# A change to a kernel

A Trainium2 kernel in Tile for eight cores. Each change is traced through the code before it is run; then its result is given, and at the end why.

## The inputs

From the reference program:

~~~python
D_MODEL = 1024
BATCH = 1
SEQ = 256
DEPTH = 1
HEAD_DIM = 64
MOBA_HEADS = 8
SB_HEADS = 8
MOBA_WIDTH = MOBA_HEADS * HEAD_DIM
SB_WIDTH = SB_HEADS * HEAD_DIM
MOBA_BLOCK = 256
MOBA_TOPK = 3
MOBA_Q_CHUNK = 16
SB_Q_BLOCK = 128
MEM_TOKENS = 256
X_HEADS = 4
X_HEAD_DIM = 128
X_WIDTH = X_HEADS * X_HEAD_DIM
D_FF = 4 * D_MODEL
IN_COLS = 3 * MOBA_WIDTH + 3 * SB_WIDTH + 2 * D_MODEL
RMS_EPS = 1e-6
NEG = -1e30
kernel_name = "hybrid_moba_stickbreak_gated_block"
_drawn_inputs = setup_float32
def setup_float32(seed: int = 0) -> dict:
    key = jax.random.key(0)
    ks = jax.random.split(key, 20)
    def w(k, shape, fan_in):
        return jax.random.normal(k, shape, jnp.float32) * (fan_in ** -0.5)
    def gain(k, shape):
        return 1.0 + 0.02 * jax.random.normal(k, shape, jnp.float32)
    L = DEPTH
    return {
        "x": jax.random.normal(ks[0], (BATCH, SEQ, D_MODEL), jnp.float32),
        "mem": jax.random.normal(ks[1], (BATCH, MEM_TOKENS, D_MODEL), jnp.float32),
        "g_mix": gain(ks[2], (L, D_MODEL)),
        "w_in": w(ks[3], (L, D_MODEL, IN_COLS), D_MODEL),
        "w_br_moba": w(ks[4], (L, MOBA_WIDTH, D_MODEL), MOBA_WIDTH),
        "w_br_sb": w(ks[5], (L, SB_WIDTH, D_MODEL), SB_WIDTH),
        "w_out": w(ks[6], (L, D_MODEL, D_MODEL), D_MODEL),
        "g_cross": gain(ks[7], (L, D_MODEL)),
        "g_mem": gain(ks[8], (L, D_MODEL)),
        "w_xq": w(ks[9], (L, D_MODEL, X_WIDTH), D_MODEL),
        "w_xkv": w(ks[10], (L, D_MODEL, 2 * X_WIDTH), D_MODEL),
        "w_xo": w(ks[11], (L, X_WIDTH, D_MODEL), X_WIDTH),
        "g_mlp": gain(ks[12], (L, D_MODEL)),
        "w_up": w(ks[13], (L, D_MODEL, D_FF), D_MODEL),
        "w_down": w(ks[14], (L, D_FF, D_MODEL), D_FF),
        "g_final": gain(ks[15], (D_MODEL,)),
    }
def setup_float32(seed=0):
    import zlib
    import numpy as np
    out = dict(_drawn_inputs(seed))
    spreads = {}
    factors = {'g_mix': 5.273, 'g_cross': 8.0, 'g_mem': 8.0, 'g_mlp': 9.989, 'g_final': 8.056}
    for name, (base, spread) in spreads.items():
        noise = np.random.default_rng([zlib.crc32(name.encode()), seed]).standard_normal(out[name].shape)
        drawn = base * np.exp(spread * noise) if base else spread * noise
        out[name] = __import__('jax').numpy.asarray(drawn.astype(out[name].dtype))
    for name, factor in factors.items():
        out[name] = (out[name] * factor).astype(out[name].dtype)
    return out
def setup_inputs():
    return {k: jnp.asarray(v).astype(jnp.bfloat16) for k, v in setup_float32(0).items()}
~~~

## The kernel

This version passes the check below.

~~~python
from concourse import mybir, bass
from concourse import masks
from concourse.libnrt import PhysicalAddress, get_dma_mask_from_physical, logical_to_physical_core_id
BF = mybir.dt.bfloat16
F16 = mybir.dt.float16
F32 = mybir.dt.float32
ACT = mybir.ActivationFunctionType
OP = mybir.AluOpType
AX = mybir.AxisListType
ALL8 = ("core_a", "core_b", "hbm")
GROUPS = [list(range(8))]
EPS = 1e-6
def input_shard_spec():
    return {
        "w_br_moba": (None, None, ALL8),
        "w_br_sb": (None, None, ALL8),
        "w_out": (None, ALL8, None),
        "w_xkv": (None, None, ALL8),
        "w_up": (None, None, ALL8),
        "w_down": (None, ALL8, None),
    }
def kernel(tc, ins, outs):
    nc = tc.nc
    out = outs[0]
    x_d, mem_d, w_in = ins["x"][0], ins["mem"][0], ins["w_in"][0]
    w_qkv = w_in[:, 0:3072].rearrange("(p k) (t j h c) -> p k t j h c", k=8, t=2, j=3, h=8)
    w_gate = w_in[:, 3072:5120].rearrange("(p k) (t s c) -> p k t s c", k=8, t=2, s=8)
    with tc.manual_schedule(), tc.sbuf_pool(name="sb", bufs=1) as sb, tc.psum_pool(name="ps", bufs=7) as psp, tc.psum_pool(name="pw", bufs=1) as pwp:
        def T(name, shape, dt):
            return sb.tile(shape, dt, name=name)
        def PS(name, shape, dt=F32):
            return psp.tile(shape, dt, name=name, tag="ps")
        e0 = T("e0", [128, 8, 256], F16)
        e1 = [T("e1a", [128, 8, 128], F16), T("e1b", [128, 8, 128], F16)]
        e2 = [T("e2a", [128, 8, 128], F16), T("e2b", [128, 8, 128], F16)]
        e4 = [T("e4a", [128, 8, 64], BF), T("e4b", [128, 8, 64], BF), T("e4c", [128, 8, 128], BF)]
        pieces = [(0, (0, 1, 2, 3)), (1, (0, 1, 2, 3)), (0, (4, 5, 6, 7)), (1, (4, 5, 6)), (1, (7,))]
        e5 = [T("e5" + "abcde"[n], [128, 8, 16 * len(cbs)], BF) for n, (h, cbs) in enumerate(pieces)]
        e6 = T("e6", [32, 8, 1024], BF)
        shared = [t[:] for t in [e0] + e1 + e2 + e4 + e5 + [e6]]
        with tc.collective(replica_groups=GROUPS, shared_outs=shared, sems=15) as cc:
            sem = cc.sems
            def gather(i, dst, src):
                n = cc.remote_dma_broadcast_einops(dst[:], src, remote_sem=sem[i], repeat="R p f -> S p R f")
                cc.wait_inc(sem[i], n, acquire=[dst[:]])
            def alltoall(i, dst, src):
                n = cc.remote_dma_broadcast_einops(dst[:], src, remote_sem=sem[i], rearrange="R p S f -> S p R f")
                cc.wait_inc(sem[i], n, acquire=[dst[:]])
            def after(dma, inst):
                tc.add_manual_dep(dma.ins, inst.ins.name, mybir.DependencyInfo(mybir.DependencyClass.Sync, mybir.DependencyReason.DATA))
            x_t = T("x_t", [128, 2, 1024], BF)
            xv = x_d.rearrange("(t p) d -> p t d", p=128)
            pid_s = nc.sync.partition_id()
            nc.scalar.dma_start(out=x_t[:, 0], in_=xv[:, 0])
            nc.scalar.dma_start(out=x_t[:, 1], in_=xv[:, 1])
            gmix = T("gmix", [128, 8], BF)
            nc.scalar.dma_start(out=gmix[:], in_=ins["g_mix"][0].rearrange("(p k) -> p k", k=8))
            nc.scalar.preload_act_table_set("natural_log_exp_and_others")
            wqk = [None, None]
            for t in (1, 0):
                wqk[t] = T("wqk%d" % t, [128, 8, 2, 64], BF)
                for j in range(2):
                    nc.sync.dma_start(out=wqk[t][:, :, j], in_=w_qkv[:, :, t, j, bass.ds(pid_s, 1), :].rearrange("p k a c -> p k (a c)"))
            wv = T("wv", [128, 8, 2, 64], BF)
            for t in (1, 0):
                nc.sync.dma_start(out=wv[:, :, t], in_=w_qkv[:, :, t, 2, bass.ds(pid_s, 1), :].rearrange("p k a c -> p k (a c)"))
            wg = T("wg", [128, 8, 2, 128], BF)
            for t in range(2):
                nc.sync.dma_start(out=wg[:, :, t], in_=w_gate[:, :, t, bass.ds(pid_s, 1), :].rearrange("p k a c -> p k (a c)"))
            mem_t = T("mem_t", [128, 2, 1024], BF)
            nc.sync.dma_start(out=mem_t[:, 0], in_=mem_d[0:128, :])
            nc.sync.dma_start(out=mem_t[:, 1], in_=mem_d[128:256, :])
            wbr = T("wbr", [128, 8, 128], BF)
            nc.sync.dma_start(out=wbr[0:64], in_=ins["w_br_moba"][0].rearrange("(s d) c -> d s c", d=64))
            nc.sync.dma_start(out=wbr[64:128], in_=ins["w_br_sb"][0].rearrange("(s d) c -> d s c", d=64))
            gmem = T("gmem", [128, 8], BF)
            nc.sync.dma_start(out=gmem[:], in_=ins["g_mem"][0].rearrange("(p k) -> p k", k=8))
            glr = T("glr", [24, 128], BF)
            nc.sync.dma_start(out=glr[0:8], in_=ins["g_cross"][0].rearrange("(k p) -> k p", p=128))
            nc.sync.dma_start(out=glr[8:16], in_=ins["g_mlp"][0].rearrange("(k p) -> k p", p=128))
            nc.sync.dma_start(out=glr[16:24], in_=ins["g_final"][0:1024].rearrange("(k p) -> k p", p=128))
            wo = T("wo", [128, 1024], BF)
            nc.sync.dma_start(out=wo[:, 0:256], in_=ins["w_out"][0][:, 0:256])
            nones = T("nones", [128, 128], BF)
            nc.vector.memset(nones[:], -1.0)
            wz = T("wz", [128, 512], BF)
            nc.vector.memset(wz[:], 0.0)
            idb = T("idb", [128, 128], BF)
            masks.make_identity(nc, idb[:])
            id2 = T("id2", [128, 2, 256], BF)
            nc.vector.memset(id2[:], 0.0)
            ones_m = T("ones_m", [128, 128], BF)
            nc.vector.memset(ones_m[:], 1.0 / 1024)
            ones_h = T("ones_h", [128, 128], F16)
            nc.vector.memset(ones_h[:], 1.0)
            epst = T("epst", [128, 1], F32)
            nc.vector.memset(epst[:], EPS)
            ngm = T("ngm", [128, 128], BF)
            nc.vector.memset(ngm[:], 0.0)
            slopes = T("slopes", [128, 8], F32)
            for h in range(8):
                nc.vector.memset(slopes[:, h:h + 1], 2.0 ** (-(h + 1)))
            nsuf = T("nsuf", [128, 128], BF)
            nc.gpsimd.affine_select(out=nsuf[:], in_=nones[:], pattern=[[-1, 128]], compare_op=OP.is_ge, fill=0.0, base=0, channel_multiplier=1)
            nc.gpsimd.affine_select(out=ngm[:], in_=ngm[:], pattern=[[1, 128]], compare_op=OP.is_gt, fill=-1e30, base=0, channel_multiplier=-1)
            ali = T("ali", [128, 384], F32)
            nc.gpsimd.iota(ali[:, 0:128], pattern=[[1, 128]], base=0, channel_multiplier=-1, allow_small_or_imprecise_dtypes=True)
            nc.gpsimd.iota(ali[:, 128:384], pattern=[[1, 256]], base=-128, channel_multiplier=-1, allow_small_or_imprecise_dtypes=True)
            nc.gpsimd.affine_select(out=ali[:, 0:128], in_=ali[:, 0:128], pattern=[[-1, 128]], compare_op=OP.is_ge, fill=-1e32, base=0, channel_multiplier=1)
            nc.gpsimd.affine_select(out=ali[:, 128:384], in_=ali[:, 128:384], pattern=[[-1, 256]], compare_op=OP.is_ge, fill=-1e32, base=128, channel_multiplier=1)
            pid_p = nc.gpsimd.partition_id()
            gmem_f = T("gmem_f", [128, 8], F32)
            slope = T("slope", [128, 1], F32)
            nc.gpsimd.tensor_copy(slope[:], slopes[:, bass.ds(pid_p, 1)])
            ali_b = T("ali_b", [128, 384], BF)
            nc.gpsimd.tensor_scalar(ali_b[:], ali[:], slope[:], None, op0=OP.mult)
            sel = T("sel", [128, 2, 32], BF)
            nc.gpsimd.tensor_copy(id2[:, 0, 0:128], idb[:])
            nc.gpsimd.tensor_copy(id2[:, 1, 128:256], idb[:])
            nc.gpsimd.tensor_copy(sel[:], id2[:].rearrange("p u (k e) -> p u k e", e=8)[:, :, :, bass.ds(pid_p, 1)].rearrange("p u k e -> p u (k e)"))
            nc.gpsimd.memset(e6[:].rearrange("p r j -> p (r j)").bitcast(F32), 0.0)
            warm = pwp.tile([128, 512], F32, name="warm", tag="pw")
            def keep_warm(n):
                for _ in range(n):
                    nc.tensor.matmul(warm[:], nones[:], wz[:], start=True, stop=True)
            keep_warm(5)
            idf = T("idf", [128, 128], F32)
            nc.vector.tensor_copy(idf[:], idb[:])
            dm16 = T("dm16", [128, 16], F32)
            nc.vector.tensor_reduce(dm16[:], idb[:].rearrange("p (c t) -> p t c", t=16), axis=AX.X, op=OP.add)
            idh = T("idh", [128, 128], F16)
            nc.vector.tensor_copy(idh[:], idb[:])
            gmix_f = T("gmix_f", [128, 8], F32)
            junk = T("junk", [128, 1024], F32)
            xss = T("xss", [128, 2], F32)
            rstd = T("rstd", [128, 2], F32)
            junk2 = T("junk2", [128, 1024], BF)
            nc.vector.scalar_tensor_tensor(junk2[:], x_t[:, 0], 1.0 / 1024, x_t[:, 0], OP.mult, OP.mult, accum_out=xss[:, 0:1])
            nc.vector.tensor_copy(gmix_f[:], gmix[:])
            nc.scalar.activation(junk[:], x_t[:, 1], ACT.Square, scale=1.0 / 32, accum_out=xss[:, 1:2])
            xg = T("xg", [128, 8, 256], F16)
            pts = [PS("pt", [128, 2, 256], BF) for _ in range(4)]
            for t in range(2):
                for k in range(8):
                    nc.tensor.transpose(pts[k // 2][:, k % 2, t * 128:t * 128 + 128], x_t[:, t, k::8], idb[:])
            def evac_x(k):
                if k >= 6:
                    nc.scalar.activation(xg[:, k], pts[k // 2][:, k % 2], ACT.Copy, scale=gmix_f[:, k:k + 1])
                else:
                    nc.vector.tensor_scalar(xg[:, k], pts[k // 2][:, k % 2], gmix_f[:, k:k + 1], None, op0=OP.mult)
            nc.scalar.activation(rstd[:], xss[:], ACT.Ln, bias=epst[:])
            nc.scalar.activation(rstd[:], rstd[:], ACT.Exp, scale=-0.5)
            for k in (0, 1, 2, 3, 6, 7):
                evac_x(k)
            for k in (4, 5):
                evac_x(k)
            keep_warm(1)
            zps = PS("zps", [128, 384])
            nc.tensor.matmul(zps[:, 0:128], idb[:], ngm[:], start=True, stop=True)
            nc.tensor.matmul(zps[:, 256:384], idb[:], ngm[:], start=False, stop=True, skip_group_check=True)
            rps = PS("rps", [128, 256])
            qkp = {}
            def qk_mm(t, ks, first):
                for k in ks:
                    nc.tensor.matmul(qkp[t][:], wqk[t][:, k].rearrange("p j c -> p (j c)"), xg[:, k], start=(first and k == ks[0]), stop=(k == 5))
            qkp[1] = PS("qkp", [128, 256])
            qk_mm(1, (0, 1, 2), True)
            for t in range(2):
                nc.tensor.matmul(rps[:, t * 128:t * 128 + 128], rstd[:, t:t + 1].to_broadcast([128, 128]), idf[:], start=True, stop=True)
            qk_mm(1, (3, 6, 7, 4, 5), False)
            rbc = T("rbc", [128, 256], F32)
            nc.scalar.copy(rbc[:], rps[:])
            qTs = [T("qTa", [128, 256], F32), T("qTb", [128, 256], F16)]
            kTs = [T("kTa", [128, 256], F32), T("kTb", [128, 256], F16)]
            for t in (1, 0):
                if t == 0:
                    qkp[t] = PS("qkp", [128, 256])
                    qk_mm(0, (0, 1, 2, 3, 6, 7, 4, 5), True)
                r0 = 64 * t
                nc.vector.scalar_tensor_tensor(qTs[t][r0:r0 + 64], qkp[t][0:64], 0.125, rbc[0:64], OP.mult, OP.mult)
                nc.vector.tensor_tensor(kTs[t][r0:r0 + 64], qkp[t][64:128], rbc[64:128], op=OP.mult)
            sps = [PS("sps", [128, 128]), PS("sps", [128, 256])]
            nc.tensor.matmul(sps[1][:], idb[:], ali_b[:, 128:384], start=True, stop=True)
            nc.tensor.matmul(sps[0][:], idb[:], ali_b[:, 0:128], start=True, stop=True)
            nc.tensor.matmul(zps[:, 0:256], kTs[1][64:128, 0:128], qTs[1][64:128, :], start=False, stop=True, skip_group_check=True)
            nc.tensor.matmul(zps[:, 256:384], kTs[1][64:128, 128:256], qTs[1][64:128, 128:256], start=False, stop=True, skip_group_check=True)
            vps = [PS("vps", [128, 128]) for _ in range(2)]
            def v_mm(t):
                for k in range(8):
                    nc.tensor.matmul(vps[t][:], xg[:, k, t * 128:t * 128 + 128], wv[:, k].rearrange("p t c -> p (t c)"), start=(k == 0), stop=(k == 7))
            v_mm(0)
            nc.tensor.matmul(sps[1][:], qTs[0][0:64, 128:256], kTs[0][0:64, :], start=False, stop=True, skip_group_check=True)
            nc.tensor.matmul(sps[0][:], qTs[0][0:64, 0:128], kTs[0][0:64, 0:128], start=False, stop=True, skip_group_check=True)
            az = T("az", [128, 384], F32)
            l_t = T("l_t", [128, 384], F16)
            r_hi = T("r_hi", [128, 384], BF)
            r_lo = T("r_lo", [128, 384], BF)
            nmx = T("nmx", [128, 2], F32)
            prc = T("prc", [128, 2], F32)
            psum_ = T("psum_", [128, 2], F32)
            p_t = T("p_t", [128, 384], F16)
            a_t = T("a_t", [128, 384], F16)
            v_t = T("v_t", [128, 2, 128], F16)
            tsl = (slice(0, 128), slice(128, 384))
            def suffix(lh, lo, rh):
                nc.tensor.matmul(zps[:, 0:384], lh[:], rh[:], start=False, stop=True, skip_group_check=True)
                nc.tensor.matmul(zps[:, 128:256], lo[:], rh[:, 256:384], start=False, stop=True, skip_group_check=True)
            def gate_mm(t, ks):
                for k in ks:
                    nc.tensor.matmul(gps[t][:], wg[:, k, t], xg[:, k], start=(k == 0), stop=(k == 7))
            r_f = T("r_f", [128, 384], F32)
            nc.scalar.activation(az[:], zps[:], ACT.Abs)
            nc.vector.tensor_scalar(r_f[:], zps[:], 0.0, None, op0=OP.max)
            nc.scalar.activation(az[:], az[:], ACT.Exp, scale=-1.0)
            nc.scalar.activation(l_t[:], az[:], ACT.Ln, bias=1.0)
            nc.vector.tensor_copy(r_hi[:], r_f[:])
            for t in (1, 0):
                nc.vector.tensor_reduce(nmx[:, t:t + 1], sps[t][:], axis=AX.X, op=OP.max, negate=True)
            nc.vector.tensor_tensor(r_lo[:], r_f[:], r_hi[:], op=OP.subtract)
            gps = [PS("gps", [128, 256]), PS("gps", [128, 256])]
            v_mm(1)
            suffix(nsuf, nones, r_hi)
            suffix(nsuf, nones, l_t)
            suffix(nsuf, nones, r_lo)
            nc.scalar.activation(v_t[:, 0], vps[0][:], ACT.Copy, scale=rstd[:, 0:1])
            for t in (1, 0):
                nc.scalar.activation(p_t[:, tsl[t]], sps[t][:], ACT.Exp, bias=nmx[:, t:t + 1], accum_out=psum_[:, t:t + 1])
                nc.vector.reciprocal(prc[:, t:t + 1], psum_[:, t:t + 1])
                nc.vector.tensor_scalar(p_t[:, tsl[t]], p_t[:, tsl[t]], prc[:, t:t + 1], None, op0=OP.mult)
            nc.scalar.activation(v_t[:, 1], vps[1][:], ACT.Copy, scale=rstd[:, 1:2])
            nc.scalar.activation(a_t[:], zps[:], ACT.Exp)
            mss = T("mss", [128, 3], F32)
            nc.scalar.activation(junk[:], mem_t[:, 0], ACT.Square, accum_out=mss[:, 0:1])
            nc.scalar.preload_act_table_set("sigmoid_and_others")
            ptp = [PS("ptp", [128, 128], F16), PS("ptp", [128, 256], F16)]
            pT = T("pT", [128, 384], F16)
            for i in range(2):
                nc.tensor.transpose(ptp[1][:, 128 * i:128 * i + 128], p_t[:, 128 + 128 * i:256 + 128 * i], idh[:])
            nc.vector.tensor_copy(pT[:, 128:384], ptp[1][:])
            gate_mm(0, range(0, 4))
            nc.tensor.transpose(ptp[0][:], p_t[:, 0:128], idh[:])
            nc.vector.tensor_copy(pT[:, 0:128], ptp[0][:])
            gate_mm(0, range(4, 6))
            gt = T("gt", [128, 2, 256], F32)
            def gate_act(t):
                nc.vector.tensor_tensor(gt[:, t], gps[t][:], rbc[:], op=OP.mult)
                nc.scalar.activation(gt[:, t], gt[:, t], ACT.Sigmoid)
            ops = [PS("ops", [128, 128]) for _ in range(2)]
            o_t = [T("o_ta", [128, 128], F16), T("o_tb", [128, 128], F16)]
            for h in range(2):
                for r0, src in ((64, a_t), (0, pT)):
                    nc.tensor.matmul(ops[h][r0:r0 + 64, :], v_t[:, 0, r0:r0 + 64], src[:, 128 * h:128 * h + 128], start=True, stop=(h == 0), tile_position=(0, r0))
                    if h == 1:
                        nc.tensor.matmul(ops[h][r0:r0 + 64, :], v_t[:, 1, r0:r0 + 64], src[:, 256:384], start=False, stop=True, tile_position=(0, r0))
                i_o = nc.vector.tensor_copy(o_t[h][:], ops[h][:])
                gather(1 + h, e1[h], o_t[h][:])
            nc.gpsimd.tensor_copy(gmem_f[:], gmem[:])
            after(nc.sync.dma_start(out=wo[:, 256:1024], in_=ins["w_out"][0][:, 256:1024]), i_o)
            wxkv = T("wxkv", [128, 8, 128], BF)
            nc.sync.dma_start(out=wxkv[:], in_=ins["w_xkv"][0].rearrange("(p k) c -> p k c", k=8))
            wxq = T("wxq", [128, 8, 512], BF)
            wxq_d = ins["w_xq"][0].rearrange("(k p) c -> p k c", p=128)
            for ks in (slice(0, 2), slice(2, 4), slice(4, 6)):
                nc.sync.dma_start(out=wxq[:, ks], in_=wxq_d[:, ks])
            mrs = T("mrs", [128, 2], F32)
            mg = T("mg", [128, 8, 256], F16)
            mps = [None] * 4
            gate_mm(0, range(6, 8))
            def mem_sq(h):
                hs = slice(512 * h, 512 * h + 512)
                nc.vector.scalar_tensor_tensor(junk2[:, hs], mem_t[:, 1, hs], 1.0, mem_t[:, 1, hs], OP.mult, OP.mult, accum_out=mss[:, 1 + h:2 + h])
            gate_act(0)
            mem_sq(0)
            gate_mm(1, range(8))
            def mem_tr(i):
                if i == 0:
                    mps[i] = pwp.tile([128, 2, 256], BF, name="mps_w", tag="pw")
                else:
                    mps[i] = PS("mps", [128, 2, 256], BF)
                for k in range(2):
                    for u in range(2):
                        nc.tensor.transpose(mps[i][:, k, u * 128:u * 128 + 128], mem_t[:, u, 2 * i + k::8], idb[:])
            mem_tr(0)
            glp = PS("glp", [128, 24], BF)
            nc.tensor.transpose(glp[:], glr[:], idb[0:24, 0:24])
            gl = T("gl", [128, 24], BF)
            def evac_mem(k, eng):
                if eng is nc.vector:
                    nc.vector.tensor_scalar(mg[:, k], mps[k // 2][:, k % 2], gmem_f[:, k:k + 1], None, op0=OP.mult)
                else:
                    nc.scalar.activation(mg[:, k], mps[k // 2][:, k % 2], ACT.Copy, scale=gmem_f[:, k:k + 1])
            gate_act(1)
            nc.scalar.preload_act_table_set("natural_log_exp_and_others")
            nc.vector.tensor_copy(gl[:], glp[:])
            mem_sq(1)
            nc.vector.tensor_tensor(mss[:, 1:2], mss[:, 1:2], mss[:, 2:3], op=OP.add)
            nc.scalar.activation(mrs[:], mss[:, 0:2], ACT.Ln, scale=1.0 / 1024, bias=epst[:])
            nc.scalar.activation(mrs[:], mrs[:], ACT.Exp, scale=-0.5)
            mrs_h = T("mrs_h", [128, 2], F16)
            mrs_l = T("mrs_l", [128, 2], F16)
            m0 = T("m0", [128, 256], F16)
            m1 = T("m1", [128, 256], F16)
            m_t = T("m_t", [128, 256], F16)
            for h in range(2):
                yps = [PS("yps", [128, 128]) for t in range(2)]
                for s in range(8):
                    for t in range(2):
                        nc.tensor.matmul(yps[t][:], wbr[64 * t:64 * t + 64, s], e1[h][64 * t:64 * t + 64, s], start=(s == 0), stop=(s == 7), tile_position=(64 * t, 0))
                ts = slice(128 * h, 128 * h + 128)
                nc.vector.tensor_tensor(m0[:, ts], yps[0][:], gt[:, 0, ts], op=OP.mult)
                nc.vector.tensor_tensor(m1[:, ts], yps[1][:], gt[:, 1, ts], op=OP.mult)
                nc.vector.tensor_tensor(m_t[:, ts], m0[:, ts], m1[:, ts], op=OP.add)
            mem_tr(1)
            nc.vector.tensor_copy(mrs_h[:], mrs[:])
            nc.vector.tensor_tensor(mrs_l[:], mrs[:], mrs_h[:], op=OP.subtract)
            evac_mem(0, nc.vector)
            xp = [T("xpa", [128, 8, 4, 32], F16), T("xpb", [128, 8, 4, 32], F16)]
            wps = {}
            for h in range(2):
                for j in range(2):
                    wps[h, j] = PS("wp_", [128, 4, 128])
                    for c in range(4):
                        cb = 4 * j + c
                        nc.tensor.matmul(wps[h, j][:, c], wo[:, 128 * cb:128 * cb + 128], m_t[:, 128 * h:128 * h + 128], start=True, stop=True)
            def evac_w(copy, h, j):
                return copy(xp[j][:, :, :, 16 * h:16 * h + 16].rearrange("p s c t -> p c s t"), wps[h, j][:].rearrange("p c (t s) -> p c s t", s=8))
            for h in range(2):
                evac_w(nc.scalar.copy, h, 0)
                i_xp = evac_w(nc.vector.tensor_copy, h, 1)
            for j in range(2):
                alltoall(3 + j, e2[j], xp[j][:].rearrange("p s c t -> p s (c t)"))
            mem_tr(2)
            mem_tr(3)
            for k in (3, 2, 4, 5):
                evac_mem(k, nc.scalar)
            for k in (1, 6, 7):
                evac_mem(k, nc.vector)
            kvps = PS("kvps", [128, 256])
            def kv_mm(ks):
                for k in ks:
                    nc.tensor.matmul(kvps[:], wxkv[:, k], mg[:, k], start=(k == 0), stop=(k == 5))
            mrp = PS("mrp", [128, 256])
            for u in range(2):
                for v, m in enumerate((mrs_h, mrs_l)):
                    nc.tensor.matmul(mrp[:, u * 128:u * 128 + 128], m[:, u:u + 1].to_broadcast([128, 128]), idh[:], start=(v == 0), stop=(v == 1))
            mrbc = T("mrbc", [128, 256], F32)
            nc.scalar.copy(mrbc[:], mrp[:])
            after(nc.sync.dma_start(out=wxq[:, 6:8], in_=wxq_d[:, 6:8]), i_xp)
            xt = [PS("xta", [128, 4, 32]), PS("xtb", [128, 4, 32])]
            x1g = T("x1g", [128, 8, 32], F16)
            sq = T("sq", [128, 8, 32], BF)
            for h in range(2):
                for c in range(4):
                    cb = 4 * h + c
                    for u in range(2):
                        nc.tensor.matmul(xt[h][:, c], x_t[:, u, 128 * cb:128 * cb + 128], sel[:, u], start=(c == 0 and u == 0), stop=True, skip_group_check=True)
            kv_mm((0, 3, 1, 2, 4, 6, 7, 5))
            kv_t = T("kv_t", [128, 256], F16)
            def x1_half(h):
                for r in range(8):
                    nc.tensor.matmul(xt[h][:].rearrange("p c t -> p (c t)"), idh[:], e2[h][:, r], start=False, stop=True, skip_group_check=True)
                hs = slice(4 * h, 4 * h + 4)
                if h == 1:
                    nc.scalar.activation(sq[:, hs], xt[h][:], ACT.Square)
                nc.vector.tensor_tensor(x1g[:, hs], xt[h][:], gl[:, hs].unsqueeze(2).to_broadcast([128, 4, 32]), op=OP.mult)
                if h == 0:
                    nc.scalar.activation(sq[:, hs], xt[h][:], ACT.Square)
            i_kv = nc.vector.tensor_tensor(kv_t[:], kvps[:], mrbc[:], op=OP.mult)
            gather(0, e0, kv_t[:])
            x1_half(0)
            x1_half(1)
            wxo = T("wxo", [128, 4, 1024], BF)
            wxo_d = ins["w_xo"][0].rearrange("(k p) c -> p k c", p=128)
            for i in range(4):
                d = nc.sync.dma_start(out=wxo[:, :, 256 * i:256 * i + 256], in_=wxo_d[:, :, 256 * i:256 * i + 256])
                if i == 0:
                    after(d, i_kv)
            wup = T("wup", [128, 8, 512], BF)
            wup_d = ins["w_up"][0].rearrange("(k p) c -> p k c", p=128)
            for ks in (slice(0, 2), slice(4, 5)):
                nc.sync.dma_start(out=wup[:, ks], in_=wup_d[:, ks])
            q2p = PS("q2p", [128, 4, 32])
            def q2_mm(ks):
                for k in ks:
                    for h in range(4):
                        nc.tensor.matmul(q2p[:, h], wxq[:, k, 128 * h:128 * h + 128], x1g[:, k], start=(k == 0 and h == 0), stop=(k == 7), skip_group_check=True)
            ssp = PS("ssp", [128, 32])
            def ss_mm(ks):
                for k in ks:
                    nc.tensor.matmul(ssp[:], ones_m[:], sq[:, k], start=(k == 0), stop=(k == 7))
            q2_mm(range(0, 4))
            ss_mm(range(8))
            q2_mm(range(4, 8))
            r1 = T("r1", [128, 32], F32)
            q2T = T("q2T", [128, 4, 32], F16)
            nc.scalar.activation(r1[:], ssp[:], ACT.Ln, bias=epst[:])
            nc.scalar.activation(r1[:], r1[:], ACT.Exp, scale=-0.5)
            nc.vector.scalar_tensor_tensor(q2T[:], q2p[:], 128 ** -0.5, r1[:].unsqueeze(1).to_broadcast([128, 4, 32]), OP.mult, OP.mult)
            s2p = PS("s2p", [128, 256])
            for h in range(4):
                nc.tensor.matmul(s2p[32 * h:32 * h + 32, :], q2T[:, h], e0[:, h], start=True, stop=True, tile_position=(0, 32 * h))
            vx = T("vx", [128, 4, 2, 128], F16)
            vtp = [PS("vtp", [128, 2, 2, 128], F16) for _ in range(2)]
            for h in range(4):
                for m in range(2):
                    nc.tensor.transpose(vtp[h // 2][:, h % 2, m], e0[:, 4 + h, 128 * m:128 * m + 128], idh[:])
            nm2 = T("nm2", [128, 1], F32)
            nc.vector.tensor_reduce(nm2[:], s2p[:], axis=AX.X, op=OP.max, negate=True)
            nc.vector.tensor_copy(vx[:, 0:2], vtp[0][:])
            p2 = T("p2", [128, 256], F16)
            l2 = T("l2", [128, 1], F32)
            nc.scalar.activation(p2[:], s2p[:], ACT.Exp, bias=nm2[:], accum_out=l2[:])
            nc.scalar.copy(vx[:, 2:4], vtp[1][:])
            nc.vector.reciprocal(l2[:], l2[:])
            p2tp = PS("p2tp", [128, 2, 128], F16)
            for m in range(2):
                nc.tensor.transpose(p2tp[:, m], p2[:, 128 * m:128 * m + 128], idh[:])
            dl = T("dl", [128, 128], F16)
            nc.vector.tensor_scalar(dl[:], idh[:], l2[:], None, op0=OP.mult)
            lbp = PS("lbp", [128, 128])
            nc.tensor.matmul(lbp[:], ones_h[:], dl[:], start=True, stop=True)
            p2T = T("p2T", [128, 2, 128], F16)
            nc.vector.tensor_copy(p2T[:], p2tp[:])
            o2p = PS("o2p", [128, 4, 32])
            for h in range(4):
                for m in range(2):
                    nc.tensor.matmul(o2p[:, h], vx[:, h, m], p2T[:, m, 32 * h:32 * h + 32], start=(m == 0), stop=(m == 1))
            lb = T("lb", [128, 4, 32], F32)
            nc.scalar.copy(lb[:], lbp[:].rearrange("p (h t) -> p h t", h=4))
            o2T = T("o2T", [128, 4, 32], F16)
            nc.vector.tensor_tensor(o2T[:], o2p[:], lb[:], op=OP.mult)
            warm = pwp.tile([128, 512], F32, name="warm2", tag="pw")
            keep_warm(2)
            hblocks = [(0, 1), (4, 5), (2, 3, 6, 7)]
            h3 = [T("h3" + "abc"[n], [128, len(cbs), 32], BF) for n, cbs in enumerate(hblocks)]
            sq2 = T("sq2", [128, 8, 2, 2, 16], BF)
            i_h3 = []
            def x2_blocks(n, o, c0):
                j = c0 // 4
                for cb in (c0, c0 + 1):
                    for h in range(4):
                        nc.tensor.matmul(xt[j][:, cb % 4], wxo[:, h, 128 * cb:128 * cb + 128], o2T[:, h], start=False, stop=True, skip_group_check=True)
                i_h3.append(nc.vector.tensor_tensor(h3[n][:, o:o + 2], xt[j][:, c0 % 4:c0 % 4 + 2], gl[:, 8 + c0:10 + c0].unsqueeze(2).to_broadcast([128, 2, 32]), op=OP.mult))
            for n, cbs in enumerate(hblocks):
                for o in range(0, len(cbs), 2):
                    x2_blocks(n, o, cbs[o])
                gather((5, 6, 12)[n], e4[n], h3[n][:].rearrange("p c t -> p (c t)"))
            for j in range(2):
                nc.scalar.activation(sq2[:, 4 * j:4 * j + 4].rearrange("p c h i t -> p (c h) i t"), xt[j][:].rearrange("p c (h t) -> p (c h) t", h=2).unsqueeze(2).to_broadcast([128, 8, 2, 16]), ACT.Square)
            for k in (5, 2, 3, 6, 7):
                d = nc.sync.dma_start(out=wup[:, k], in_=wup_d[:, k])
                if k in (5, 6):
                    after(d, i_h3[0 if k == 5 else 3])
            wdn = T("wdn", [128, 4, 1024], BF)
            wdn_d = ins["w_down"][0].rearrange("(k p) c -> p k c", p=128)
            for i in range(4):
                fs, cs = slice(2 * (i % 2), 2 * (i % 2) + 2), slice(512 * (i // 2), 512 * (i // 2) + 512)
                nc.sync.dma_start(out=wdn[:, fs, cs], in_=wdn_d[:, fs, cs])
            keep_warm(1)
            ups = [PS("ups", [128, 256]) for _ in range(4)]
            u2 = T("u2", [128, 4, 256], BF)
            u_r = T("u_r", [128, 4, 256], BF)
            def up_mm(n):
                cbs = hblocks[n]
                e4v = e4[n][:].rearrange("p r (c t) -> p c r t", c=len(cbs))
                order = [(i, f) for i in range(min(2, len(cbs))) for f in range(4)] + [(i, f) for f in range(4) for i in range(2, len(cbs))]
                for i, f in order:
                        k = cbs[i]
                        nc.tensor.matmul(ups[f][:], wup[:, k, 128 * f:128 * f + 128], e4v[:, i], start=(k == 0), stop=(k == 7))
            up_mm(0)
            ss2p = PS("ss2p", [128, 32])
            for k in range(8):
                nc.tensor.matmul(ss2p[:].rearrange("p (h t) -> p h t", h=2), ones_m[:], sq2[:, k, :, 0], start=(k == 0), stop=(k == 7))
            d2 = T("d2", [128, 32], F32)
            nc.vector.tensor_scalar(d2[:], ss2p[:], EPS, None, op0=OP.add)
            x2d = T("x2d", [128, 8, 32], F32)
            x2d_h = T("x2d_h", [128, 8, 32], BF)
            x2d_l = T("x2d_l", [128, 8, 32], BF)
            for j in range(2):
                nc.vector.tensor_tensor(x2d[:, 4 * j:4 * j + 4], xt[j][:], d2[:].unsqueeze(1).to_broadcast([128, 4, 32]), op=OP.mult)
            ez = T("ez", [128, 32], F32)
            nc.vector.scalar_tensor_tensor(ez[:], d2[:], EPS, d2[:], OP.mult, OP.mult)
            nc.gpsimd.tensor_copy(x2d_h[:], x2d[:])
            nc.gpsimd.tensor_tensor(x2d_l[:], x2d[:], x2d_h[:], op=OP.subtract)
            def rows_ms(dst, sq_, cbs):
                for cb in cbs:
                    for g in range(4):
                        nc.tensor.matmul(dst[32 * g:32 * g + 32], sq_(cb).rearrange("p i t -> p (i t)"), ones_m[:, 0:1], start=(cb == 0), stop=(cb == 7), tile_position=(0, 32 * g), skip_group_check=True)
            up_mm(1)
            up_mm(2)
            for f in range(4):
                nc.scalar.activation(u_r[:, f], ups[f][:], ACT.Relu)
                nc.vector.tensor_tensor(u2[:, f], u_r[:, f], u_r[:, f], op=OP.mult)
            eb = T("eb", [128, 2], F32)
            ezd = T("ezd", [128, 2, 16], F32)
            for h in range(2):
                nc.vector.scalar_tensor_tensor(ezd[:, h], ez[:, 16 * h:16 * h + 16], 1.0, dm16[:], OP.mult, OP.mult, accum_out=eb[:, h:h + 1])
            u2v = u2[:].rearrange("p f (s h t) -> p f h s t", s=8, h=2)
            p5 = [T("p5" + "abcde"[n], [128, 8, len(cbs), 16], BF) for n, (h, cbs) in enumerate(pieces)]
            for n, (h, cbs) in enumerate(pieces):
                tiles = [cbs[i:i + 2] for i in range(0, len(cbs), 2)]
                dps = [PS("dps", [128, len(bs), 128]) for bs in tiles]
                for fs in (((0,), (1,), (2,), (3,)) if n == 0 else ((0, 1), (2, 3)) if n < 3 else ((0, 1, 2, 3),)):
                    for dp, bs in zip(dps, tiles):
                        for i, cb in enumerate(bs):
                            for f in fs:
                                nc.tensor.matmul(dp[:, i].rearrange("p (s t) -> p s t", s=8), wdn[:, f, 128 * cb:128 * cb + 128], u2v[:, f, h], start=(f == 0 and i == 0), stop=(f == 3), skip_group_check=True)
                for m, (dp, bs) in enumerate(zip(dps, tiles)):
                    dst = p5[n][:, :, 2 * m:2 * m + len(bs)].rearrange("p s b t -> p b s t")
                    (nc.vector.tensor_copy if m else nc.scalar.copy)(dst, dp[:].rearrange("p b (s t) -> p b s t", s=8))
                alltoall((7, 8, 9, 13, 14)[n], e5[n], p5[n][:].rearrange("p s b t -> p s (b t)"))
            zp = [[PS("zp", [128, 4, 16]) for q in range(2)] for h in range(2)]
            def preload(h):
                for q in range(2):
                    for v, part in enumerate((x2d_h, x2d_l)):
                        nc.tensor.matmul(zp[h][q][:], idb[:], part[:, 4 * q:4 * q + 4, 16 * h:16 * h + 16], start=(v == 0), stop=True, skip_group_check=True)
            sq3 = [T("sq3" + "ab"[h], [128, 8, 2, 16], BF) for h in range(2)]
            zg = [T("zg" + "ab"[h], [128, 8, 16], BF) for h in range(2)]
            fin = [T("fin" + "ab"[h], [128, 128], BF) for h in range(2)]
            r3 = [T("r3" + "ab"[h], [128, 1], F32) for h in range(2)]
            r3p, zr = {}, {}
            def zsum(n):
                h, cbs = pieces[n]
                q, o = cbs[0] // 4, cbs[0] % 4
                for r in range(8):
                    nc.tensor.matmul(zp[h][q][:, o:o + len(cbs)].rearrange("p c t -> p (c t)"), idb[:], e5[n][:, r], start=False, stop=True, skip_group_check=True)
            def square_gain(h, q):
                square(h, q)
                gain(h, q)
            def square(h, q):
                qs = slice(4 * q, 4 * q + 4)
                zv = zp[h][q][:].unsqueeze(2).to_broadcast([128, 4, 2, 16])
                nc.scalar.activation(sq3[h][:, qs], zv, ACT.Square)
            def gain(h, q):
                qs = slice(4 * q, 4 * q + 4)
                nc.vector.tensor_tensor(zg[h][:, qs], zp[h][q][:], gl[:, 16 + 4 * q:20 + 4 * q].unsqueeze(2).to_broadcast([128, 4, 16]), op=OP.mult)
            def sums(h, q):
                if q == 0:
                    r3p[h] = PS("r3p", [128, 1])
                rows_ms(r3p[h], lambda cb: sq3[h][:, cb], range(4 * q, 4 * q + 4))
            def to_rows(h):
                zr[h] = PS("zr", [128, 128])
                for g in range(4):
                    nc.tensor.matmul(zr[h][32 * g:32 * g + 32], zg[h][:, 2 * g:2 * g + 2].rearrange("p j t -> p (j t)"), idb[:], start=True, stop=True, tile_position=(0, 32 * g), skip_group_check=True)
            def norm(h):
                nc.scalar.activation(r3[h][:], r3p[h][:], ACT.Ln, bias=eb[:, h:h + 1])
                nc.scalar.activation(r3[h][:], r3[h][:], ACT.Exp, scale=-0.5)
            def finish(h):
                if h:
                    nc.vector.tensor_scalar(fin[h][:], zr[h][:], r3[h][:], None, op0=OP.mult)
                else:
                    nc.scalar.activation(fin[h][:], zr[h][:], ACT.Copy, scale=r3[h][:])
            preload(0)
            zsum(0)
            square_gain(0, 0)
            preload(1)
            zsum(1)
            square_gain(1, 0)
            zsum(2)
            square_gain(0, 1)
            sums(0, 0)
            zsum(3)
            sums(0, 1)
            norm(0)
            zsum(4)
            to_rows(0)
            finish(0)
            square(1, 1)
            gain(1, 1)
            sums(1, 0)
            sums(1, 1)
            norm(1)
            to_rows(1)
            finish(1)
            for arm in tc.SwitchCoreId([mybir.EngineType.Pool]):
                rank = arm.logical % 8
                masks_ = []
                for r in range(8):
                    src = logical_to_physical_core_id(arm.logical - rank + r, arm.node_id_4)
                    dst = logical_to_physical_core_id(arm.logical - rank, arm.node_id_4)
                    masks_.append(get_dma_mask_from_physical(src, dst))
                to = PhysicalAddress.from_phys(dst, node_id=arm.node_id_4)
                n_in = sum(bin(m).count("1") for m in masks_)
                for h in range(2):
                    for g in range(8):
                        cc.remote_dma(e6[16 * h:16 * h + 16, rank, 128 * g:128 * g + 128], fin[h][16 * g:16 * g + 16], remote_sem=sem[10 + h], pid=to.pnc, routing_id=to.rid, dma_engine_mask=masks_[rank])
                if rank == 0:
                    for h in range(2):
                        cc.wait_inc(sem[10 + h], 8 * n_in, acquire=[e6[16 * h:16 * h + 16]])
            ov = out[0].rearrange("(h t r) j -> h t r j", h=2, r=8)
            for h in range(2):
                nc.sync.dma_start(out=ov[h], in_=e6[16 * h:16 * h + 16])
~~~

## The check

Each version is built for the chip and then run in the instruction-level simulator with its race detector on. The run must end, and the outputs must be finite and agree with the reference within bounds. A version can fail by a data race, a semaphore race, a deadlock, NaN or inf, wrong values, a read of memory that it has not written, or a refusal by the build. The simulator fills memory that was never written with NaN and refuses most reads of bytes that still belong to an earlier tile. Tile gives a tile its slot at its first write; tiles of one tag take their slots in the order in which the code first writes them, while other ready work may be reordered; a deadlock over slots is found when the kernel is built.

## Change 1, to the kernel above

~~~diff
--- before.py
+++ after.py
@@ -36,8 +36,8 @@
         e4 = [T("e4a", [128, 8, 64], BF), T("e4b", [128, 8, 64], BF), T("e4c", [128, 8, 128], BF)]
         pieces = [(0, (0, 1, 2, 3)), (1, (0, 1, 2, 3)), (0, (4, 5, 6, 7)), (1, (4, 5, 6)), (1, (7,))]
         e5 = [T("e5" + "abcde"[n], [128, 8, 16 * len(cbs)], BF) for n, (h, cbs) in enumerate(pieces)]
-        e6 = T("e6", [32, 8, 1024], BF)
-        shared = [t[:] for t in [e0] + e1 + e2 + e4 + e5 + [e6]]
+        e6 = [nc.dram_tensor("e6" + "ab"[h], [16, 8, 1024], BF).ap() for h in range(2)]
+        shared = [t[:] for t in [e0] + e1 + e2 + e4 + e5] + e6
         with tc.collective(replica_groups=GROUPS, shared_outs=shared, sems=15) as cc:
             sem = cc.sems
             def gather(i, dst, src):
@@ -118,7 +118,6 @@
             nc.gpsimd.tensor_copy(id2[:, 0, 0:128], idb[:])
             nc.gpsimd.tensor_copy(id2[:, 1, 128:256], idb[:])
             nc.gpsimd.tensor_copy(sel[:], id2[:].rearrange("p u (k e) -> p u k e", e=8)[:, :, :, bass.ds(pid_p, 1)].rearrange("p u k e -> p u (k e)"))
-            nc.gpsimd.memset(e6[:].rearrange("p r j -> p (r j)").bitcast(F32), 0.0)
             warm = pwp.tile([128, 512], F32, name="warm", tag="pw")
             def keep_warm(n):
                 for _ in range(n):
@@ -565,8 +564,8 @@
             zsum(4)
             to_rows(0)
             finish(0)
+            gain(1, 1)
             square(1, 1)
-            gain(1, 1)
             sums(1, 0)
             sums(1, 1)
             norm(1)
@@ -582,11 +581,11 @@
                 to = PhysicalAddress.from_phys(dst, node_id=arm.node_id_4)
                 n_in = sum(bin(m).count("1") for m in masks_)
                 for h in range(2):
-                    for g in range(8):
-                        cc.remote_dma(e6[16 * h:16 * h + 16, rank, 128 * g:128 * g + 128], fin[h][16 * g:16 * g + 16], remote_sem=sem[10 + h], pid=to.pnc, routing_id=to.rid, dma_engine_mask=masks_[rank])
+                    if True:
+                        cc.remote_dma(e6[h][:, rank].rearrange("t (g n) -> g t n", g=8), fin[h][:], remote_sem=sem[10 + h], pid=to.pnc, routing_id=to.rid, dma_engine_mask=masks_[rank])
                 if rank == 0:
                     for h in range(2):
-                        cc.wait_inc(sem[10 + h], 8 * n_in, acquire=[e6[16 * h:16 * h + 16]])
+                        cc.wait_inc(sem[10 + h], n_in, acquire=[e6[h]])
             ov = out[0].rearrange("(h t r) j -> h t r j", h=2, r=8)
             for h in range(2):
-                nc.sync.dma_start(out=ov[h], in_=e6[16 * h:16 * h + 16])
+                nc.sync.dma_start(out=ov[h], in_=e6[h])
~~~

### Trace

1. The hunks, in order.
   - `e6` alters from one SBUF tile `[32, 8, 1024]` to two DRAM tensors `e6a` and `e6b`, each `[16, 8, 1024]` bf16. The `shared` list takes the two APs directly.
   - The Pool `memset` of `e6` to 0.0 goes.
   - `gain(1, 1)` moves ahead of `square(1, 1)`. Both read PSUM tile `zp[1][1]`, and they write `zg[1]` and `sq3[1]`.
   - Eight remote DMAs per half become one per half, on `sem[10 + h]`.
   - Rank 0's wait falls from `8 * n_in` to `n_in`, with `acquire=[e6[h]]`.
   - The last two DMAs read `e6[h]` instead of `e6[16 * h:16 * h + 16]`.

2. Space. The old tile took 8 * 1024 * 2 = 16384 bytes on each partition, reserved on all 128. That reservation disappears from SBUF, so space only grows. Each DRAM tensor holds 16 * 8 * 1024 * 2 = 262144 bytes, which is small for HBM. The names `e6a` and `e6b` clash with no other tensor name.

3. Are all uses of `e6` consistent with a list? `e6[h][:, rank]` indexes the list and then the AP. `acquire=[e6[h]]` passes one AP, and `in_=e6[h]` passes one AP. `shared` concatenates a list of APs with a list of APs. No old slice such as `e6[16 * h:...]` remains.

4. Does the single remote DMA put the right rows in the right place?
   - The destination is `e6[h][:, rank]`, shape [16, 1024], rearranged by `"t (g n) -> g t n"` with g=8 to [8, 16, 128]. The source `fin[h][:]` is [128, 128].
   - Row-major source row p pairs with (g, t) = (p // 16, p % 16). Old trip g=0 sent rows 0..15 to columns 0..127, g=3 sent rows 48..63 to columns 384..511, and g=7 sent rows 112..127 to columns 896..1023. The new pattern gives the same pairs.
   - The element count is 16384 on both sides.
   - The two sides differ in rank, 2 against 3. Whether `remote_dma` insists on equal shapes is not printed, and the Trainium skill does not say. The SBUF side keeps its partitions in dim 0, and the split dims lie on the DRAM side, where a stepped pattern is legal.

5. Semaphore values. `n_in` is the sum of the mask bits over the eight sources. Before, each source issued eight DMAs per half, giving `8 * n_in`. Now each source issues one per half, giving `n_in`. `sem[10]` and `sem[11]` are each used by one half only and by no gather or alltoall: the other indices are 0 to 9 and 12 to 14. The wait asks for the full count, and the Trainium skill's DMA page takes only the full count as proof that all data landed. No early pass is possible.

6. Do the senders overlap in memory? Sender `rank` writes `e6[h][:, rank]`. Row t starts at element t * 8192 + rank * 1024 and spans 1024 elements. Senders 0, 4 and 7 at t=0 cover 0..1023, 4096..5119 and 7168..8191. They are disjoint, and within one DMA each element is named once. On rank 0 the eight senders cover every element of both tensors.

7. The moved `gain`. It reads `zp[1][1]` after the `zsum(4)` matmuls, and `gl`, which was written long before. It writes `zg[1][:, 4:8]`, which `to_rows(1)` reads later. `square(1, 1)` writes `sq3[1][:, 4:8]`, which `sums(1, 1)` reads afterwards. VectorE and ScalarE both read that PSUM bank. Two readers in the same bank and quadrant would collide, but Tile's bank tracking serialises two engines on one tensor's bank, now with the vector instruction first. Neither waits on the other's result, so no cycle appears. No PSUM tile is first written in a changed order: `gain` and `square` allocate none, and `r3p` and `zr` for half 1 are still first written after both.

8. Can the remote write target DRAM? The stores go to the peer's `e6[h]` with `pid=to.pnc` and `routing_id=to.rid`, and the tensors are in `shared_outs`. The Trainium skill's page on hangs speaks of a remote DMA into HBM as an ordinary case. The lines inside `tc.collective` that handle a DRAM AP are not shown, so nothing is settled against it here.

9. On rank 0, is the final read ordered? `cc.wait_inc(sem[10 + h], n_in, acquire=[e6[h]])` names exactly the AP that `nc.sync.dma_start(out=ov[h], in_=e6[h])` reads. The shapes [16, 8, 1024] agree with `"(h t r) j -> h t r j"` where t = 256 / 16 = 16. The half-0 acquire no longer shares a tensor with half 1. This closes for rank 0.

10. On ranks 1 to 7, who writes `e6[h]` before that same read?
    - The destination core of every remote DMA is computed as `logical_to_physical_core_id(arm.logical - rank, arm.node_id_4)`, which is rank 0 of the group. No sender addresses ranks 1 to 7.
    - The wait is under `if rank == 0:`.
    - The two output DMAs stand outside the switch and carry no rank condition, so all eight cores run them.
    - Before the change the Pool line `nc.gpsimd.memset(e6[:]...bitcast(F32), 0.0)` wrote all 32 partitions on every core, so ranks 1 to 7 read zeros.
    - That was the only local writer. Its removal leaves no writer for `e6a` and `e6b` on seven cores.

11. Does another line fill those bytes? The `nc.dram_tensor(...)` call passes a name, a shape and a dtype, with no initial value. Listing `e6` in `shared_outs` publishes the tensors; no printed line stores into them. The `acquire` is not executed on those ranks and would not write data anyway. So the two output DMAs on ranks 1 to 7 read 262144 bytes each that were never stored. The simulator's fill for such memory is NaN, and the check lists a read of unwritten memory as a failure.

12. Could it be tolerated? The passing version returned zeros on ranks 1 to 7, so the comparison with the reference must rest on rank 0's output. If unwritten DRAM is left unflagged and only rank 0's output is examined, the version survives. Neither condition is shown by a printed line. The removed memset served exactly those seven ranks, since on rank 0 every byte was covered by the senders.

13. Weighing. Mapping, semaphore counts, the moved `gain` and rank 0's ordering all hold. The 2-D against 3-D shapes and DRAM in `shared_outs` remain smaller build risks. The fault that the printed lines make certain on every schedule is the output DMA on ranks 1 to 7 reading unwritten `e6[h]`. It should be met as a read of never-written memory, or otherwise as NaN in those cores' outputs. The forecast is failure by such a read, with real room for a pass if only rank 0 is inspected.

Verdict before the run: it reads memory that it has not written, or goes out of bounds (chance of passing: 42 in 100).

### Result

The version produced NaN or inf.

~~~text
concourse.bass_interp.WorkerFailure: Worker process crashed during simulation: 2 (exit code 1), 4 (exit code 1), 5 (exit code 1), 6 (exit code 1), 7 (exit code 1), 8 (exit code 1)
Worker 2 raised bass_rust.NonfiniteError: e6a has 131072 nan elements, 100%
(The other workers' errors are in this exception's `raised`, and on stderr.)
~~~

## Trying a fix

Steps 10 and 11 found it: on ranks 1 to 7 nothing stores into `e6a`, so all 16 * 8 * 1024 = 131072 elements are NaN. The zeros must return, in `e6b` too, completed before any sender reaches rank 0.

~~~diff
--- before.py
+++ after.py
@@ -119,4 +119,8 @@
             nc.gpsimd.tensor_copy(id2[:, 1, 128:256], idb[:])
             nc.gpsimd.tensor_copy(sel[:], id2[:].rearrange("p u (k e) -> p u k e", e=8)[:, :, :, bass.ds(pid_p, 1)].rearrange("p u k e -> p u (k e)"))
+            u2 = T("u2", [128, 4, 256], BF)
+            nc.gpsimd.memset(u2[:], 0.0)
+            for h in range(2):
+                nc.sync.dma_start(out=e6[h].rearrange("t r j -> (t r) j"), in_=u2[:].rearrange("p f j -> p (f j)"))
             warm = pwp.tile([128, 512], F32, name="warm", tag="pw")
             def keep_warm(n):
@@ -458,5 +462,4 @@
             keep_warm(1)
             ups = [PS("ups", [128, 256]) for _ in range(4)]
-            u2 = T("u2", [128, 4, 256], BF)
             u_r = T("u_r", [128, 4, 256], BF)
             def up_mm(n):
~~~

Both tensors get 128 * 1024 zeros on every core. The later writes of `u2` wait for those DMAs, and `p5`, `alltoall(7)` and each peer's `fin` come after them, so the zeros precede every remote store. `u2` keeps its size. The remaining risks are the unproved remote DMA with a rank-2 source and a rank-3 DRAM destination, and Tile's treatment of a local DMA into a shared DRAM tensor. A pass is likely. Chance of passing: 77 in 100.

The patched version passed the check.

The run confirms that zeros stored locally in both tensors cure the fault; the patched version was not run on a chip. "The zeros must return" is too strong: keeping ranks 1 to 7 from the output read would remove that read too, though `out` would then stay unwritten on them. The patch gives up the memset's deletion: a Pool memset and two DMAs run on every core, needlessly on rank 0, and `u2`'s later writes wait for them. On ranks 1 to 7 it only puts zeros in place of unwritten bytes; the rows that rank 0 stores are the same with or without it.

## Why change 1 failed

The rule is the check's own: memory never written holds NaN, so on every core that runs a DMA out of one of the kernel's own buffers, the bytes it reads must have been written before, by that core or by a peer. In the passing kernel the Pool `memset` of `e6` protected the output DMAs, which carry no rank condition. The message prints no rank, so that Worker 2 is one of ranks 1 to 7 is likely; of the six workers that crashed, at least five must be.

On a chip only the checker objects: those seven cores would copy leftover DRAM bytes into their own `out`, while rank 0 still waits for its `n_in` and stores the right rows (not run).

The trace in hindsight. The trace reached the real cause, and steps 10 and 11 decided it. The 262144 bytes of step 11 are the message's elements at two bytes each. Step 13 put a refused read first and NaN second; the message shows the NaN form, in the source of the output DMA.

Step 12's claim that the comparison rests on rank 0 is an inference from the zeros that the passing kernel left on the other ranks. The patched version leaves such zeros again and passes, which agrees with it. The message shows that step 12's other condition, unwritten DRAM left unflagged, does not hold. The doubts in steps 4 and 8, about 2-D against 3-D shapes and a DRAM target in `shared_outs`, are settled for the tools: the patched version keeps both. It keeps the moved `gain` and the lower count too, and no second fault shows.

To carry over. When a change deletes a memset or moves a buffer that only one core receives into, list for every other core who writes those bytes before each read that runs without a rank condition.
